# A change to a kernel

A Trainium2 kernel in Tile for eight cores. Each change is traced through the code before it is run; then its result is given, and at the end why.

## The inputs

From the reference program:

~~~python
D_MODEL = 1024
BATCH = 1
SEQ = 1024
DEPTH = 2
CHUNK = 64
LEFT_CHUNKS = 8
BAND = LEFT_CHUNKS + 1
ATTN_HEAD_DIM = 64
ATTN_HEADS = D_MODEL // ATTN_HEAD_DIM
MAX_REL = 256
DN_HEAD_DIM = 128
DN_HEADS = D_MODEL // DN_HEAD_DIM
DN_WIDTH = DN_HEADS * DN_HEAD_DIM
CONV_K = 4
D_FF = 4 * D_MODEL
EPS = 1e-6
N_MIXERS = 2
N_ATTN_LAYERS = (DEPTH + 1) // 2
N_DN_LAYERS = DEPTH // 2
kernel_name = "hybrid_chunk_attn_gated_deltanet_encoder"
_drawn_inputs = setup_float32
def setup_float32(seed: int = 0) -> dict:
    key = jax.random.key(0)
    ks = jax.random.split(key, 18)
    f32 = jnp.float32
    def nrm(k, shape, fan_in, gain=1.0):
        return jax.random.normal(k, shape, f32) * (gain * fan_in ** -0.5)
    def gains(k, shape):
        return 1.0 + 0.02 * jax.random.normal(k, shape, f32)
    NA, NB = N_ATTN_LAYERS, N_DN_LAYERS
    x = jax.random.normal(ks[0], (BATCH, SEQ, D_MODEL), f32)
    attn_norm = gains(ks[1], (NA, D_MODEL))
    attn_w_qkv = nrm(ks[2], (NA, D_MODEL, 3 * D_MODEL), D_MODEL)
    attn_rel_bias = 0.1 * jax.random.normal(ks[3], (NA, ATTN_HEADS, 2 * MAX_REL + 1), f32)
    attn_w_o = nrm(ks[4], (NA, D_MODEL, D_MODEL), D_MODEL)
    dn_norm = gains(ks[5], (NB, D_MODEL))
    dn_w_in = nrm(ks[6], (NB, D_MODEL, 4 * DN_WIDTH + 2 * DN_HEADS), D_MODEL)
    dn_conv_w = nrm(ks[7], (NB, CONV_K, 3 * DN_WIDTH), CONV_K)
    dn_a_log = jnp.log(jax.random.uniform(ks[8], (NB, DN_HEADS), f32, 1.0, 16.0))
    dt = jnp.exp(jax.random.uniform(ks[9], (NB, DN_HEADS), f32,
                                    math.log(1e-3), math.log(1e-1)))
    dn_dt_bias = dt + jnp.log(-jnp.expm1(-dt))
    dn_head_norm = gains(ks[10], (NB, DN_HEAD_DIM))
    dn_w_o = nrm(ks[11], (NB, DN_WIDTH, D_MODEL), DN_WIDTH)
    mlp_norm = gains(ks[12], (DEPTH, D_MODEL))
    mlp_w_up = nrm(ks[13], (DEPTH, D_MODEL, D_FF), D_MODEL)
    mlp_w_down = nrm(ks[14], (DEPTH, D_FF, D_MODEL), D_FF, gain=0.5)
    final_norm = gains(ks[15], (D_MODEL,))
    return {"x": x, "attn_norm": attn_norm, "attn_w_qkv": attn_w_qkv,
            "attn_rel_bias": attn_rel_bias, "attn_w_o": attn_w_o,
            "dn_norm": dn_norm, "dn_w_in": dn_w_in, "dn_conv_w": dn_conv_w,
            "dn_a_log": dn_a_log, "dn_dt_bias": dn_dt_bias, "dn_head_norm": dn_head_norm,
            "dn_w_o": dn_w_o, "mlp_norm": mlp_norm, "mlp_w_up": mlp_w_up,
            "mlp_w_down": mlp_w_down, "final_norm": final_norm}
def setup_float32(seed=0):
    import zlib
    import numpy as np
    out = dict(_drawn_inputs(seed))
    spreads = {}
    factors = {'attn_norm': 8.0,
     'attn_rel_bias': 5.131,
     'dn_norm': 3.475,
     'dn_head_norm': 16.223,
     'mlp_norm': 3.303,
     'final_norm': 8.173}
    for name, (base, spread) in spreads.items():
        noise = np.random.default_rng([zlib.crc32(name.encode()), seed]).standard_normal(out[name].shape)
        drawn = base * np.exp(spread * noise) if base else spread * noise
        out[name] = __import__('jax').numpy.asarray(drawn.astype(out[name].dtype))
    for name, factor in factors.items():
        out[name] = (out[name] * factor).astype(out[name].dtype)
    return out
def setup_inputs():
    return {k: jnp.asarray(v).astype(jnp.bfloat16) for k, v in setup_float32(0).items()}
~~~

## The kernel

This version passes the check below. Parts that the changes do not touch are left out, as marked.

~~~python
import random
import concourse.bass as bass
import concourse.tile as tile
from concourse import mybir
_N = 8
_AX = ("core_a", "core_b", "hbm")
BF = mybir.dt.bfloat16
F16 = mybir.dt.float16
F32 = mybir.dt.float32
AF = mybir.ActivationFunctionType
ALU = mybir.AluOpType
X = mybir.AxisListType.X
NEG = -1.0e30
EPS = 1e-6
def input_shard_spec():
    return {
        "attn_rel_bias": (None, _AX, None),
        "dn_a_log": (None, _AX),
        "dn_dt_bias": (None, _AX),
    }
def kernel(tc, ins, outs):
    nc = tc.nc
    out = outs[0]
    pid = nc.sync.partition_id()
    P = 128
    GROUPS = [list(range(_N))]
    x_in = ins["x"][0]
    wqkv_in = ins["attn_w_qkv"][0]
    win_in = ins["dn_w_in"][0]
    RING = 10
    cpool = tc.alloc_tile_pool(name="const", bufs=1)
    wpool = tc.alloc_tile_pool(name="wring", bufs=RING)
    def ctile(shape, dt, name, bufs=1, tag=None):
        return cpool.tile(shape, dt, name=name, tag=tag or name, bufs=bufs)
    nc.scalar.preload_act_table_set("natural_log_exp_and_others")
    last_dma = [None]
    def wload(kind, layer, c):
        t = wpool.tile([P, 4096], BF, name="wchunk", tag="wchunk")
        if kind == "din":
            src = win_in[:, c * 512:(c + 1) * 512].rearrange("(b p) n -> p b n", p=P)
            v = t[:].rearrange("p (b n) -> p b n", b=8)
        elif kind == "up":
            src = ins["mlp_w_up"][layer][:, c * 512:(c + 1) * 512].rearrange("(b p) n -> p b n", p=P)
            v = t[:].rearrange("p (b n) -> p b n", b=8)
        elif kind == "down":
            src = ins["mlp_w_down"][layer][c * 512:(c + 1) * 512, :].rearrange("(f p) n -> p f n", p=P)
            v = t[:].rearrange("p (f n) -> p f n", f=4)
        elif kind == "wo":
            src = ins["attn_w_o"][0][c * 512:(c + 1) * 512, :].rearrange("(f p) n -> p f n", p=P)
            v = t[:].rearrange("p (f n) -> p f n", f=4)
        else:
            src = ins["dn_w_o"][0][c * 512:(c + 1) * 512, :].rearrange("(f p) n -> p f n", p=P)
            v = t[:].rearrange("p (f n) -> p f n", f=4)
        last_dma[0] = nc.sync.dma_start(out=v, in_=src)
        return v
# ... lines 56 to 71 left out
    ap_ = tc.alloc_tile_pool(name="attn", bufs=1)
    def atile(shape, dt, name, bufs=1):
        return ap_.tile(shape, dt, name=name, tag=name, bufs=bufs)
    pa = tc.alloc_tile_pool(name="psA", bufs=1, space=bass.MemoryType.PSUM)
    def pstile(shape, dt, tag, bufs):
        return pa.tile(shape, dt, name=tag, tag=tag, bufs=bufs)
    def warm(ps, rhs, n):
        for _ in range(n):
            nc.tensor.matmul(ps, lhsT=warmB[:, 0:P], rhs=rhs, start=True, stop=True)
    x_sb = [None] * 8
    wq_raw = atile([P, 3, 8, P], BF, "wq_raw")
    def load_x(t):
        x_sb[t] = ap_.tile([P, 1024], BF, name="x%d" % t, tag="x", bufs=4)
        nc.sync.dma_start(out=x_sb[t][:], in_=x_in[t * P:(t + 1) * P, :])
    def load_wq(w):
        nc.sync.dma_start(out=wq_raw[:, w, :, :],
                          in_=wqkv_in[:, bass.ds(pid * P + w * 1024, P)].rearrange("(b p) n -> p b n", p=P))
# ... lines 89 to 94 left out
    def load_bias():
        for h in range(2):
            src = relsb[0:1, h, 129:130]
            src = bass.AP(tensor=src.tensor, offset=src.offset, ap=[list(src.ap[0]), [1, P], [1, 640]])
            nc.sync.dma_start(out=Fb[:, h, :], in_=src)
        nc.gpsimd.memset(Fb[0:64, :, 0:64], NEG)
        nc.gpsimd.memset(Fb[64:128, :, 576:640], NEG)
# ... lines 102 to 116 left out
    for w in range(3):
        nc.sync.dma_start(out=rows[25 + 4 * w:29 + 4 * w, :], in_=cw_in[:, bass.ds(pid * P + w * 1024, P)])
    x_own = ctile([P, 1024], BF, "x_own", tag="snd3")
    nc.sync.dma_start(out=x_own[:], in_=x_in[bass.ds(pid * P, P), :])
    wab = ctile([P, 8, 16], BF, "wab")
    ab2 = ctile([P, 2], BF, "ab2")
    wf = ctile([P, 1024], BF, "wf")
    wo_t = [wload("wo", 0, c) for c in range(2)]
    with nc.allow_non_contiguous_dma(reason="narrow columns"):
        nc.sync.dma_start(out=wab[:], in_=win_in[:, 4096:4112].rearrange("(b p) n -> p b n", p=P))
    nc.sync.dma_start(out=ab2[:, 0:1], in_=ins["dn_a_log"][0:1, :].partition_broadcast(P))
    nc.sync.dma_start(out=ab2[:, 1:2], in_=ins["dn_dt_bias"][0:1, :].partition_broadcast(P))
    up_t = {0: [wload("up", 0, c) for c in range(RING - 2)]}
    nc.sync.dma_start(out=wf[:], in_=ins["final_norm"][:].partition_broadcast(P))
    vecA = ctile([P, 8], F32, "vecA")
    vecs = ctile([P, 48], F32, "vecs")
    wq = atile([P, 3, 8, P], F16, "wq")
    hT = [atile([P, 8, 512], BF, "hT%d" % i) for i in range(2)]
    qpad = [[atile([P, 512], F16, "qp%d%d" % (h, i)) for i in range(2)] for h in range(2)]
    kT = atile([P, 1024], F16, "kT")
    V = atile([P, 8, P], F16, "V")
# ... lines 138 to 142 left out
    rs8 = atile([P, 8], F32, "rs8")
    sa = _Sched({"m": 4, "s": 2, "Sn": 4, "Pm": 5, "PT": 4, "ot": 3, "junk": 1, "D": 1})
    op = sa.op
    MM = 0.513e-3
    at = {}
    def a_square(t):
        junk = atile([P, 1024], BF, "junk", 1)
        nc.scalar.activation(out=junk[:], in_=x_sb[t][:], func=AF.Square, accum_out=ssq[:, t:t + 1])
    def a_flip(t):
        at["x", t] = pstile([P, 8, P], BF, "m", 4)
        for b in range(8):
            nc.tensor.transpose(at["x", t][:, b, :], x_sb[t][:, b * P:(b + 1) * P], identB[:])
    def a_vec():
        at["v"] = pstile([P, 1024], BF, "m", 4)
        nc.tensor.transpose(at["v"][:, 0:8], rowsA[:], identB[0:8, 0:8])
    def a_fold(w):
        (nc.gpsimd if w == 2 else nc.vector).tensor_tensor(
            out=wq[:, w, :, :], in0=wq_raw[:, w, :, :], in1=vecA[:].unsqueeze(2).to_broadcast([P, 8, P]), op=ALU.mult)
    def a_warm(n):
        if n == 0:
            at["warm"] = pstile([P, 512], F32, "m", 4)
        for _ in range(2):
            nc.tensor.matmul(at["warm"][:], lhsT=warmB[:, 0:P], rhs=warmB[:], start=True, stop=True)
    XR = [3.9, 4.8, 7.7, 8.5, 10.9, 11.7, 12.5, 13.3]
    WR = {1: 6.95, 0: 10.0, 2: 15.2}
# ... lines 168 to 171 left out
    op("DVE", 0.11, lambda: nc.vector.tensor_copy(vecA[:], at["v"][:, 0:8]), ["vp"], ["vecA"], [("m", "vp")])
# ... lines 173 to 177 left out
        op("DVE", 0.6, lambda t=t: nc.vector.tensor_copy(hT[t // 4][:, :, (t % 4) * P:(t % 4 + 1) * P], at["x", t][:]),
           [("xf", t)], [("hT", t)], [("m", "xf", t)])
    def a_D(i):
        at["D", i] = atile([P, 4, P], F32, "D", 1)
        (nc.gpsimd if i else nc.vector).tensor_tensor(
            out=at["D", i][:], in0=identF[:].unsqueeze(1).to_broadcast([P, 4, P]),
            in1=rs8[:, 4 * i:4 * i + 4].unsqueeze(2).to_broadcast([P, 4, P]), op=ALU.mult)
    def a_rbm(i):
        at["rbp", i] = pstile([P, 512], F32, "m", 4)
        nc.tensor.matmul(at["rbp", i][:], lhsT=onesF[:], rhs=at["D", i][:].rearrange("p a b -> p (a b)"), start=True,
                         stop=True)
    def a_rbc(i):
        at["rb", i] = atile([P, 512], F32, "rb%d" % i)
        nc.scalar.copy(at["rb", i][:], at["rbp", i][:])
    def a_proj(i, w, hh):
        if hh == 0:
            at["pj", i, w] = pstile([P, 512], F32, "m", 4)
        for b in range(4 * hh, 4 * hh + 4):
            nc.tensor.matmul(at["pj", i, w][:], lhsT=wq[:, w, b, :], rhs=hT[i][:, b, :], start=(b == 0), stop=(b == 7))
    def a_q(i, h):
        sl = slice(64 * h, 64 * h + 64)
        nc.vector.scalar_tensor_tensor(out=qpad[h][i][sl, :], in0=at["pj", i, 0][sl, :], scalar=0.125,
                                       in1=at["rb", i][sl, :], op0=ALU.mult, op1=ALU.mult)
    def a_v(t):
        i, t4 = t // 4, t % 4
        if t4 % 2 == 0:
            at["vp", t // 2] = pstile([P, 2, P], F32, "m", 4)
        for b in range(8):
            nc.tensor.matmul(at["vp", t // 2][:, t % 2, :], lhsT=hT[i][:, b, t4 * P:(t4 + 1) * P], rhs=wq[:, 2, b, :],
                             start=(b == 0), stop=(b == 7))
# ... lines 208 to 221 left out
        op("DVE", 0.6, lambda i=i: nc.vector.tensor_tensor(out=kT[:, i * 512:(i + 1) * 512], in0=at["pj", i, 1][:],
                                                           in1=at["rb", i][:], op=ALU.mult),
           [("pj", i, 1, 1), ("rb", i)], [("kT", i)], [("m", "pj", i, 1)])
# ... lines 225 to 231 left out
    def a_score(t, h):
        kb0 = max(0, t - 4)
        n = t - kb0 + 1
        if t < 4:
            if h == 0:
                at["S2", t] = pstile([P, 1024], F32, "s", 2)
            S = at["S", t, h] = at["S2", t][:, 512 * h:512 * h + 512]
        else:
            S = at["S", t, h] = pstile([P, 1024], F32, "s", 2)
# ... lines 241 to 244 left out
    def a_bias(t, h, n):
        at["Sn", t, h] = atile([P, 640], F32, "Sn", 4)
        at["nm", t, h] = atile([P, 1], F32, "nm", 8)
        nc.vector.tensor_tensor_reduce(out=at["Sn", t, h][:, 0:n * P], in0=at["S", t, h][:, 0:n * P],
                                       in1=Fb[:, h, n * P - 1::-1], scale=-1.0, scalar=3.0e38, op0=ALU.add, op1=ALU.min,
                                       accum_out=at["nm", t, h][:])
    def a_exp(t, h, n):
        at["Pm", t, h] = atile([P, 640], F16, "Pm", 5)
        at["rsum", t, h] = atile([P, 1], F32, "rsum", 8)
        nc.scalar.activation(out=at["Pm", t, h][:, 0:n * P], in_=at["Sn", t, h][:, 0:n * P], func=AF.Exp,
                             bias=at["nm", t, h][:], scale=-1.0, accum_out=at["rsum", t, h][:])
    def a_rec(t, h):
        at["rr", t, h] = atile([P, 1], F32, "rr", 8)
        nc.vector.reciprocal(at["rr", t, h][:], at["rsum", t, h][:])
    def a_pflip(t, h, n):
        at["tp", t, h] = pstile([P, 8, P], F16, "m", 4)
        for i in range(n):
            nc.tensor.transpose(at["tp", t, h][:, i, :], at["Pm", t, h][:, i * P:(i + 1) * P], identH[:])
    def a_pcopy(t, h, n):
        at["PT", t, h] = atile([P, 5, P], F16, "PT", 4)
        nc.vector.tensor_copy(at["PT", t, h][:, 0:n, :], at["tp", t, h][:, 0:n, :])
    def a_val(t, h, n):
        kb0 = max(0, t - 4)
        if h == 0:
            at["o", t] = pstile([P, 2, 64], F32, "m", 4)
        for i in range(n):
            nc.tensor.matmul(at["o", t][:, h, :], lhsT=at["PT", t, h][:, i, :], rhs=V[:, kb0 + i, h * 64:h * 64 + 64],
                             start=(i == 0), stop=(i == n - 1))
    def a_norm(t, h):
        if ("ok", t) not in at:
            at["ok", t] = atile([P, P], BF, "o_tok", 3)
        nc.scalar.mul(at["ok", t][:, h * 64:h * 64 + 64], at["o", t][:, h, :], at["rr", t, h][:])
    def a_oflip(t):
        at["of", t] = pstile([P, P], BF, "m", 4)
        nc.tensor.transpose(at["of", t][:], at["ok", t][:], identB[:])
    for t in range(8):
        n = t - max(0, t - 4) + 1
        for h in range(2):
            u = (t, h)
            SB = ("s", t) if t < 4 else ("s",) + u
# ... lines 285 to 300 left out
        op("DVE", 0.13, lambda t=t: nc.vector.tensor_copy(o_all[:, t * P:(t + 1) * P], at["of", t][:]), [("of", t)],
           [("oa", t)], [("m", "w", "of", t)])
    ENG = mybir.EngineType
    with tc.manual_schedule(engines={ENG.PE, ENG.Activation, ENG.DVE, ENG.Pool}):
        sa.run(3000); print("ATEND", sa.end)
    def vec_rest():
        vps = pstile([P, 1024], BF, "m", 4)
        nc.tensor.transpose(vps[:, 0:37], rows[0:37, :], identB[0:37, 0:37])
        nc.vector.tensor_copy(vecs[:, 0:37], vps[:, 0:37])
# ... lines 310 to 318 left out
    for w in range(3):
        for j in range(4):
            nc.gpsimd.tensor_scalar(out=cdiag[:, w, j, :], in0=identF[:], scalar1=vecs[:, 25 + 4 * w + j:26 + 4 * w + j],
                                    scalar2=1.0, op0=ALU.mult, op1=ALU.mult)
    pa.release()
    ap_.release()
    def a2a(dst, src):
        with tc.collective(replica_groups=GROUPS, shared_outs=[dst], sems=1) as cc:
            (recv,) = cc.sems
            cc.remote_dma_broadcast_einops(dst, src, remote_sem=recv, rearrange="R p (S t) -> S p R t")
            return cc.wait_inc(recv, 16, acquire=[dst])
    oT = ctile([P, 8, P], BF, "oT", tag="snd0")
    a2a(oT[:], o_all[:])
    pb = tc.alloc_tile_pool(name="psB", bufs=8, space=bass.MemoryType.PSUM, reuse_waits="tile")
    def bank(shape=None, dt=F32):
        return pb.tile(shape or [P, 512], dt, name="bk", tag="bk", bufs=8)
    wps = bank()
    warm(wps[:], o_all[:, 512:1024], 8)
    def out_proj(wt, oT_, resT, vm, nm_):
        xnT = ctile([P, 8, P], F32, nm_ + "T")
# ... lines 339 to 352 left out
        return xnT, xwT, sq
    def mlp_up(layer, xwT, r2=None):
        aT = ctile([P, 32, P], BF, "aT")
        for c in range(8):
            if c >= len(up_t[layer]):
                up_t[layer].append(wload("up", layer, c))
            wt = up_t[layer][c]
            ps = bank([P, 4, P])
            for f in range(4):
                for b in range(8):
                    nc.tensor.matmul(ps[:, f, :], lhsT=wt[:, b, f * P:(f + 1) * P], rhs=xwT[:, b, :],
                                     start=(b == 0), stop=(b == 7))
            r = ctile([P, 4, P], BF, "relu", 3)
            nc.scalar.activation(out=r[:], in_=ps[:], func=AF.Relu)
            r_ = r
            if r2 is not None:
                r_ = ctile([P, 4, P], BF, "relu2", 2)
                nc.gpsimd.tensor_tensor(out=r_[:], in0=r[:], in1=r2[:].unsqueeze(1).to_broadcast([P, 4, P]),
                                        op=ALU.mult)
            nc.vector.tensor_tensor(out=aT[:, c * 4:(c + 1) * 4, :], in0=r[:], in1=r_[:], op=ALU.mult)
        return aT
# ... lines 374 to 376 left out
        nc.tensor.matmul(ssp[:], lhsT=onesB[:], rhs=sq1[:, b, :], start=(b == 0), stop=(b == 7))
    r2 = ctile([P, P], F32, "r2")
    nc.vector.tensor_scalar(out=r2[:], in0=ssp[:], scalar1=1.0 / 1024, scalar2=EPS, op0=ALU.mult, op1=ALU.add)
    nc.vector.reciprocal(r2[:], r2[:])
    aT = mlp_up(0, x1w, r2)
    yb = [bank([P, 4, P]) for _ in range(2)]
    dts_ = [wload("down", 0, c) for c in range(8)]
    order = [(c, f, cb) for c in range(6) for f in range(4) for cb in range(8)]
    order += [(c, f, qd * 2 + cb) for qd in range(4) for c in (6, 7) for f in range(4) for cb in range(2)]
    for (c, f, cb) in order:
        ff = c * 4 + f
        nc.tensor.matmul(yb[cb // 4][:, cb % 4, :], lhsT=dts_[c][:, f, cb * P:(cb + 1) * P], rhs=aT[:, ff, :],
                         start=(ff == 0 and cb % 4 == 0), stop=(ff == 31), skip_group_check=True)
    din_t = {c: wload("din", 0, c) for c in (2, 3, 0, 1, 4, 5, 6, 7)}
    dp = tc.alloc_tile_pool(name="dn", bufs=1, reuse_waits="tile")
    def dtile(shape, dt, name, bufs=1):
        return dp.tile(shape, dt, name=name, tag=name, bufs=bufs)
    jge = dtile([P, P], BF, "jge")
    nc.gpsimd.memset(jge[:], 1.0)
    nc.gpsimd.affine_select(out=jge[:], in_=jge[:], compare_op=ALU.is_ge, fill=0.0, base=0, pattern=[[1, P]],
                            channel_multiplier=-1)
    jgt = dtile([P, P], BF, "jgt")
# ... lines 399 to 402 left out
    nc.gpsimd.memset(mcap[:], 0.0)
    nc.gpsimd.affine_select(out=mcap[:], in_=mcap[:], compare_op=ALU.is_ge, fill=NEG, base=0, pattern=[[1, P]],
                            channel_multiplier=-1)
    lm = dtile([P, 7, P], BF, "lm")
# ... lines 407 to 430 left out
    zT = dtile([P, 1024], BF, "zT")
    ab = dtile([P, 8, 2], F32, "ab")
# ... lines 433 to 446 left out
    nc.scalar.activation(out=nega[:], in_=abf[:, 0:1], func=AF.Exp)
    nc.vector.tensor_scalar(out=nega[:], in0=nega[:], scalar1=-1.0, scalar2=None, op0=ALU.mult)
    G = 4
    T = 256
    o_dn = ctile([P, 1024], BF, "o_dn", tag="snd1")
    W2 = [P, 2, P]
    env = {}
    sch = _Sched({"m": 8})
    op = sch.op
    MM = 0.513e-3
    def ts(eng, out_, in_, s1, op0, s2=None, op1=None):
        kw = {} if op1 is None else {"op1": op1}
        eng.tensor_scalar(out=out_, in0=in_, scalar1=s1, scalar2=s2, op0=op0, **kw)
    def stt(out_, in0, s, in1, op0, op1):
        nc.vector.scalar_tensor_tensor(out=out_, in0=in0, scalar=s, in1=in1, op0=op0, op1=op1)
    def tt(eng, out_, in0, in1, op_):
        eng.tensor_tensor(out=out_, in0=in0, in1=in1, op=op_)
    x2T = ctile([P, 8, P], F32, "x2T")
    sq2 = ctile([P, 8, P], BF, "x1sq")
    x2w = ctile([P, 8, P], BF, "x2w", tag="x1w")
    rd = ctile([P, P], F32, "rd")
    rdc = ctile([P, 1], F32, "rdc")
    for qd in range(4):
# ... lines 470 to 477 left out
    def ssq_row():
        env["sr"] = bank([P, 132])
        for b in range(8):
            nc.tensor.matmul(env["sr"][:, 0:P], lhsT=onesB[:], rhs=sq2[:, b, :], start=(b == 0), stop=(b == 7))
        for b in range(8):
            nc.tensor.matmul(env["sr"][:, P:P + 1], lhsT=sq2[:, b, :], rhs=onesB[:, 0:1], start=(b == 0), stop=(b == 7))
# ... lines 484 to 490 left out
    snd = [ctile([P, 1024], BF, "snd%d" % w) for w in range(4)]
    sab = ctile([P, 16], F32, "sab")
    X2W = [("x2w", q_) for q_ in range(4)]
    def ab_mm():
        env["ab"] = bank([P, 16])
        for b in range(8):
            nc.tensor.matmul(env["ab"][:], lhsT=x2w[:, b, :], rhs=wab[:, b, :], start=(b == 0), stop=(b == 7))
    op("PE", 0.5, ab_mm, X2W, ["abp"], ["ab"])
    op("DVE", 0.1, lambda: ts(nc.vector, sab[:].rearrange("p (s t) -> p t s", t=2),
                              env["ab"][:].rearrange("p (t s) -> p t s", t=2), rdc[:], ALU.mult), ["abp", "rdc"], ["sab"],
       ["ab"])
    def send(i, dst, src):
        cc.remote_dma_broadcast_einops(dst, src, remote_sem=cc.sems[i], rearrange="R p (S t) -> S p R t")
        env["arrived"] = cc.wait_inc(cc.sems[i], 16, acquire=[dst])
    def proj(w, hf, h4):
        if h4 == 0:
            env["pj", w, hf] = bank([P, 4, P])
        for b in range(8):
            nc.tensor.matmul(env["pj", w, hf][:, h4, :], lhsT=din_t[2 * w + hf][:, b, h4 * P:(h4 + 1) * P],
                             rhs=x2w[:, b, :], start=(b == 0), stop=(b == 7))
    op("NET", 1.6, lambda: send(4, ab[:], sab[:]), ["sab"], ["abs"])
    dsts = [p_[:, 32:1056].rearrange("p (r t) -> p r t", r=8) for p_ in pr] + [zT[:].rearrange("p (r t) -> p r t", r=8)]
    prev = []
    for w in (1, 0, 2, 3):
        for hf in range(2):
            for h4 in range(4):
                op("PE", 8 * P * MM, lambda w=w, hf=hf, h4=h4: proj(w, hf, h4), (prev or X2W), [("pj", w, hf, h4)],
                   [("pj", w, hf)])
                prev = [("pj", w, hf, h4)]
            op("DVE", 0.6, lambda w=w, hf=hf: tt(nc.vector, snd[w][:, hf * 512:(hf + 1) * 512].rearrange("p (a t) -> p a t", a=4),
                                                 env["pj", w, hf][:], rd[:].unsqueeze(1).to_broadcast([P, 4, P]), ALU.mult),
               [("pj", w, hf, 3), "rd"], [("snd", w, hf)], [("pj", w, hf)])
        op("NET", 1.8, lambda w=w: send(w, dsts[w], snd[w][:]), [("snd", w, 0), ("snd", w, 1)], [("rx", w)])
    op("DVE", 0.13, lambda: ts(nc.vector, av[:], ab[:, :, 0], abf[:, 1:2], ALU.add), ["abs"], ["av"])
    op("DVE", 0.08, lambda: stt(aneg[:], av[:], -1.0, av[:], ALU.mult, ALU.min), ["av"], ["an"])
    op("ACT", 0.1, lambda: nc.scalar.activation(out=aneg[:], in_=aneg[:], func=AF.Exp), ["an"], ["an1"])
    op("ACT", 0.1, lambda: nc.scalar.activation(out=aneg[:], in_=aneg[:], func=AF.Ln, bias=1.0), ["an1"], ["an2"])
    op("DVE", 0.08, lambda: stt(av[:], av[:], 0.0, aneg[:], ALU.max, ALU.add), ["an2", "av"], ["sp"])
    op("DVE", 0.13, lambda: ts(nc.vector, g[:], av[:], nega[:], ALU.mult), ["sp"], ["g"])
    op("ACT", 0.1, lambda: nc.scalar.activation(out=beta[:], in_=ab[:, :, 1], func=AF.Exp, scale=-1.0), ["abs"], ["b0"])
    op("DVE", 0.07, lambda: ts(nc.vector, beta[:], beta[:], 1.0, ALU.add), ["b0"], ["b1"])
    op("DVE", 0.12, lambda: nc.vector.reciprocal(beta[:], beta[:]), ["b1"], ["beta"])
    def gcum():
        env["gp"] = bank([P, 512])
        nc.tensor.matmul(env["gp"][:, 0:8], lhsT=utF[:], rhs=g[:], start=True, stop=True)
    op("PE", 0.1, gcum, ["g"], ["gp"], ["gp"])
    op("DVE", 0.07, lambda: nc.vector.tensor_copy(gcc[:], env["gp"][:, 0:8]), ["gp"], ["gcc"], ["gp"])
    op("ACT", 0.1, lambda: nc.scalar.activation(out=egc[:], in_=gcc[:], func=AF.Exp), ["gcc"], ["egc"])
    for hf in range(2):
        sl = slice(hf * 4, hf * 4 + 4)
        def grow(hf=hf):
            ps = env["gr", hf] = bank([P, 4, P])
            for k in range(4):
                nc.tensor.matmul(ps[:, k, :], lhsT=g[:, 4 * hf + k:4 * hf + k + 1].to_broadcast([P, P]), rhs=utF[:],
                                 start=True, stop=True)
        def gdif(k, hf=hf):
            if k == 0:
                env["dif", hf] = ctile([P, 4, P], F32, "dif%d" % hf, tag=("xT", "x1T")[hf])
            stt(env["dif", hf][:, k, :], env["gr", hf][:, k, :], gcc[:, 4 * hf + k:4 * hf + k + 1], mcap[:],
                ALU.subtract, ALU.min)
# ... lines 551 to 554 left out
        op("DVE", 0.07, lambda hf=hf, sl=sl: nc.vector.tensor_copy(gl[:, sl], env["gr", hf][:, :, P - 1]), [("gr", hf)],
           [("gl", hf)], [("gr", hf)])
# ... lines 557 to 563 left out
    def group(gi):
        ch = slice(2 * gi, 2 * gi + 2)
        hf = gi // 2
        e = {}
        K = lambda *a: (gi,) + a
        def conv(w):
            e["c", w] = bank([P, T])
            for j in range(4):
                nc.tensor.matmul(e["c", w][:], lhsT=cdiag[:, w, j, :], rhs=pr[w][:, 29 + gi * T + j:29 + gi * T + j + T],
                                 start=(j == 0), stop=(j == 3))
        def tanh(w):
            e["th", w] = dtile([P, T], BF, "th", 4)
            nc.scalar.activation(out=e["th", w][:], in_=e["c", w][:], func=AF.Tanh, scale=0.5)
        def silu(w):
            e["s", w] = dtile([P, T], BF, "s2_%d" % w, 4)
            stt(e["s", w][:], e["th", w][:], 1.0, e["c", w][:], ALU.add, ALU.mult)
        def square(w):
            e["q", w] = dtile([P, T], BF, "sqr%d" % w, 3)
            nc.scalar.square(e["q", w][:], e["s", w][:])
        for w in (1, 0, 2):
            op("PE", 4 * T * MM, lambda w=w: conv(w), [("rx", w)], [K("c", w)], [K("c", w)])
            op("ACT", 0.26, lambda w=w: tanh(w), [K("c", w), "an2", "b0"], [K("th", w)], [K("c", w)])
            op("DVE", 0.34, lambda w=w: silu(w), [K("th", w)], [K("s", w)], [K("c", w)])
            if w < 2:
                op("ACT", 0.31, lambda w=w: square(w), [K("s", w)], [K("q", w)])
        def ssum():
            e["sk"] = bank([P, 4])
            for w in (1, 0):
                for k in range(2):
                    nc.tensor.matmul(e["sk"][:, w * 2 + k:w * 2 + k + 1], lhsT=e["q", w][:, k * P:(k + 1) * P],
                                     rhs=onesB[:, 0:1], start=True, stop=True)
            for n_ in ("skh", "r2c", "srt"):
                e[n_] = dtile([P, 4], F32, n_, 4)
            for n_ in ("sc", "nsc", "vsc", "fq", "so", "fo"):
                e[n_] = dtile([P, 2], F32, n_, 4)
        op("PE", 0.2, ssum, [K("q", 0), K("q", 1)], [K("sk")], [K("sk")])
        op("DVE", 0.07, lambda: ts(nc.vector, e["skh"][:], e["sk"][:], 4 * EPS, ALU.add), [K("sk")], [K("skh")], [K("sk")])
        op("DVE", 0.09, lambda: nc.vector.reciprocal(e["r2c"][:], e["skh"][:]), [K("skh")], [K("r2c")])
        op("DVE", 0.07, lambda: tt(nc.vector, e["sc"][:], beta[:, ch], e["r2c"][:, 2:4], ALU.mult), [K("r2c"), "beta"],
           [K("sc")])
        op("POOL", 0.98, lambda: tt(nc.gpsimd, e["srt"][:], e["skh"][:], half[:, 0:4], ALU.pow), [K("skh")], [K("srt")])
        op("DVE", 0.07, lambda: ts(nc.vector, e["nsc"][:], e["sc"][:], -1.0, ALU.mult), [K("sc")], [K("nsc")])
        op("DVE", 0.07, lambda: ts(nc.vector, e["vsc"][:], e["srt"][:, 2:4], 0.5, ALU.mult), [K("srt")], [K("vsc")])
        op("DVE", 0.07, lambda: stt(e["fq"][:], e["srt"][:, 0:2], DNS, e["r2c"][:, 0:2], ALU.mult, ALU.mult), [K("srt")],
           [K("fq")])
        def gram(q):
            w = 1 - q
            e["g", q] = bank(W2)
            for k in range(2):
                ksl = slice(k * P, (k + 1) * P)
                nc.tensor.matmul(e["g", q][:, k, :], lhsT=e["s", 1][:, ksl], rhs=e["s", w][:, ksl], start=True, stop=True)
        def nmul(k):
            if k == 0:
                e["NT"] = dtile(W2, BF, "NT", 4)
            stt(e["NT"][:, k, :], e["g", 0][:, k, :], e["sc"][:, k:k + 1], dti[:, 2 * gi + k, :], ALU.mult, ALU.mult)
        def qkmul():
            e["qkT"] = dtile(W2, BF, "qkT", 4)
            tt(nc.vector, e["qkT"][:], e["g", 1][:], dti[:, ch, :], ALU.mult)
        def mtmul():
            e["mt"] = dtile(W2, BF, "mt", 4)
            tt(nc.vector, e["mt"][:], e["NT"][:], lm[:, 0, :].unsqueeze(1).to_broadcast(W2), ALU.mult)
        def ysub():
            e["Y"] = dtile(W2, BF, "Y", 4)
            tt(nc.vector, e["Y"][:], identB[:].unsqueeze(1).to_broadcast(W2), e["mt"][:], ALU.subtract)
        def ctmul(l):
            e["ct", l] = dtile(W2, BF, "ct%d" % l, 4)
            tt(nc.gpsimd, e["ct", l][:], e["NT"][:], lm[:, l, :].unsqueeze(1).to_broadcast(W2), ALU.mult)
# ... lines 631 to 640 left out
        def xflip():
            e["xt"] = bank(W2, BF)
            for k in range(2):
                nc.tensor.transpose(e["xt"][:, k, :], e["Y"][:, k, :], identB[:])
        def xcopy():
            e["X"] = dtile(W2, BF, "X", 4)
            nc.vector.tensor_copy(e["X"][:], e["xt"][:])
        op("PE", 2 * P * MM, xflip, [K("Y", 0)], [K("xt")], [K("xt")])
        op("DVE", 0.2, xcopy, [K("xt")], [K("X", 0)], [K("xt")])
        def tflip():
            e["tk"] = bank([P, 4, P], BF)
            e["rhs"] = dtile([P, 2, 2 * P], BF, "rhs", 4)
            e["kd"] = dtile(W2, BF, "kd", 4)
            for k in range(2):
                nc.tensor.transpose(e["tk"][:, k, :], e["s", 2][:, k * P:(k + 1) * P], identB[:])
                nc.tensor.transpose(e["tk"][:, 2 + k, :], e["s", 1][:, k * P:(k + 1) * P], identB[:])
# ... lines 657 to 665 left out
        def qegm():
            e["qeg"] = dtile(W2, BF, "qeg", 4)
            tt(nc.gpsimd, e["qeg"][:], e["s", 0][:].rearrange("p (c t) -> p c t", c=2), egr[:, ch, :], ALU.mult)
        def eglm():
            e["eglI"] = dtile(W2, BF, "eglI", 4)
            tt(nc.gpsimd, e["eglI"][:], identB[:].unsqueeze(1).to_broadcast(W2), egl[:, ch].unsqueeze(2).to_broadcast(W2),
               ALU.mult)
        op("POOL", 0.62, qegm, [K("s", 0), ("egr", hf)], [K("qeg")])
        op("POOL", 0.57, eglm, ["egl"], [K("eglI")])
        def lev_a(l):
            e["ta", l] = bank(W2)
            for k in range(2):
                nc.tensor.matmul(e["ta", l][:, k, :], lhsT=e["ct", l][:, k, :], rhs=e["X"][:, k, :], start=True, stop=True)
        def lev_c(l):
            e["T", l] = dtile(W2, BF, "T1", 8)
            nc.scalar.copy(e["T", l][:], e["ta", l][:])
        def lev_b(l):
            b = 1 << l
            ps = e["tb", l] = bank([P, 2, 2, 64])
            Y, T1 = e["Y"], e["T", l]
            for k in range(2):
                if l < 6:
                    rv = T1[:, k, :].rearrange("p (n two b) -> p n two b", two=2, b=b)[:, :, 0, :]
                    nc.tensor.matmul(ps[:, 0, k, :].rearrange("p (n b) -> p n b", b=b), lhsT=Y[:, k, :], rhs=rv,
                                     start=True, stop=True)
                rv = Y[:, k, :].rearrange("p (n two b) -> p n two b", two=2, b=b)[:, :, 1, :]
                nc.tensor.matmul(ps[:, 1, k, :].rearrange("p (n b) -> p n b", b=b), lhsT=T1[:, k, :], rhs=rv,
                                 start=True, stop=True)
        def lev_s(l, y):
            b = 1 << l
            t_ = (e["Y"] if y else e["X"])[:].rearrange("p c (n two b) -> p (c n) two b", two=2, b=b)[:, :, y, :]
            tt(nc.vector, t_, t_, e["tb", l][:, y, :, :].rearrange("p c (n b) -> p (c n) b", b=b), ALU.subtract)
        for l in range(1, 7):
            op("PE", 2 * P * MM, lambda l=l: lev_a(l), [K("X", l - 1), K("ct", l)], [K("ta", l)], [K("ta", l)])
            op("ACT", 0.26, lambda l=l: lev_c(l), [K("ta", l)], [K("T", l)], [K("ta", l)])
            op("PE", 2 * P * MM, lambda l=l: lev_b(l), [K("T", l), K("Y", l - 1)], [K("tb", l)], [K("tb", l)])
            if l < 6:
                op("DVE", 0.2, lambda l=l: lev_s(l, 0), [K("tb", l), K("X", l - 1)], [K("X", l)], [K("tb", l)])
            op("DVE", 0.2, lambda l=l: lev_s(l, 1), [K("tb", l)], [K("Y", l)], [K("tb", l)])
        def uwmm():
            e["up"] = bank([P, 2, 2 * P])
            e["uw"] = dtile([P, 2, 2 * P], BF, "uw", 4)
            for k in range(2):
                nc.tensor.matmul(e["up"][:, k, :], lhsT=e["Y"][:, k, :], rhs=e["rhs"][:, k, :], start=True, stop=True)
        op("PE", 4 * P * MM, uwmm, [K("Y", 6)] + [K(n_, k) for n_ in ("rv", "rk") for k in range(2)], [K("up")], [K("up")])
        for k in range(2):
            op("ACT", 0.25, lambda k=k: nc.scalar.mul(e["uw"][:, k, P:2 * P], e["up"][:, k, P:2 * P], e["nsc"][:, k:k + 1]),
               [K("up"), K("nsc")], [K("w", k)], [K("up")])
            op("DVE", 0.26, lambda k=k: ts(nc.vector, e["uw"][:, k, 0:P], e["up"][:, k, 0:P], e["sc"][:, k:k + 1], ALU.mult),
               [K("up")], [K("u", k)], [K("up")])
        def aqmm(q):
            ps = e["aq", q] = bank(W2)
            if q == 0:
                e["AQ"] = dtile([P, 2, 2, P], BF, "AQ", 4)
            for k in range(2):
                nc.tensor.matmul(ps[:, k, :], lhsT=identB[:], rhs=(e["qeg"] if q else e["eglI"])[:, k, :], start=True,
                                 stop=False)
                nc.tensor.matmul(ps[:, k, :], lhsT=e["uw"][:, k, P:2 * P], rhs=(e["qkT"] if q else e["kd"])[:, k, :],
                                 start=False, stop=True)
        op("PE", 4 * P * MM, lambda: aqmm(0), [K("w", 0), K("w", 1), K("eglI"), K("kd", 0), K("kd", 1)], [K("aq", 0)],
           [K("aq", 0)])
        op("DVE", 0.33, lambda: nc.vector.tensor_copy(e["AQ"][:, 0], e["aq", 0][:]), [K("aq", 0)], [K("A")], [K("aq", 0)])
        op("PE", 4 * P * MM, lambda: aqmm(1), [K("aq", 0), K("qeg"), K("qkT")], [K("aq", 1)], [K("aq", 1)])
        op("ACT", 0.26, lambda: nc.scalar.copy(e["AQ"][:, 1], e["aq", 1][:]), [K("aq", 1)], [K("Q")], [K("aq", 1)])
        def smm(k):
            c = 2 * gi + k
            ps = env["sp", c] = bank([P, P])
            nc.tensor.matmul(ps[:], lhsT=e["kd"][:, k, :], rhs=e["uw"][:, k, 0:P], start=True, stop=(c == 0))
            if c > 0:
                nc.tensor.matmul(ps[:], lhsT=e["AQ"][:, 0, k, :], rhs=env["S", c - 1][:], start=False, stop=True)
        def scopy(c):
            env["S", c] = dtile([P, P], BF, "St", 8)
            nc.vector.tensor_copy(env["S", c][:], env["sp", c][:])
        def omm(k):
            c = 2 * gi + k
            if k == 0:
                e["ob"] = bank(W2)
            nc.tensor.matmul(e["ob"][:, k, :], lhsT=e["qkT"][:, k, :], rhs=e["uw"][:, k, 0:P], start=True, stop=(c == 0))
            if c > 0:
                nc.tensor.matmul(e["ob"][:, k, :], lhsT=e["AQ"][:, 1, k, :], rhs=env["S", c - 1][:], start=False, stop=True)
        def osq(k):
            jk = dtile([P, P], BF, "jk", 2)
            nc.scalar.activation(out=jk[:], in_=e["ob"][:, k, :], func=AF.Square, accum_out=e["so"][:, k:k + 1])
# ... lines 749 to 758 left out
        def norm_():
            tt(nc.vector, e["so"][:], e["so"][:], e["fq"][:], ALU.mult)
            tt(nc.vector, e["so"][:], e["so"][:], e["fq"][:], ALU.mult)
            ts(nc.vector, e["so"][:], e["so"][:], 1.0 / 128, ALU.mult, EPS, ALU.add)
        def scale_o(k):
            e["og", k] = dtile([P, P], BF, "og", 4)
            nc.scalar.mul(e["og", k][:], e["ob"][:, k, :], e["fo"][:, k:k + 1])
        def oflip(k):
            if k == 0:
                e["ot"] = bank(W2, BF)
            nc.tensor.transpose(e["ot"][:, k, :], e["og", k][:], identB[:])
        op("DVE", 0.6, norm_, [K("so", 0), K("so", 1), K("fq")], [K("so2")])
        op("POOL", 0.98, lambda: tt(nc.gpsimd, e["so"][:], e["so"][:], mhalf[:, 0:2], ALU.pow), [K("so2")], [K("so3")])
        op("DVE", 0.07, lambda: stt(e["fo"][:], e["so"][:], 0.5, e["fq"][:], ALU.mult, ALU.mult), [K("so3")], [K("fo")])
        for k in range(2):
            op("ACT", 0.25, lambda k=k: scale_o(k), [K("fo")] + ([K("og", 0)] if k else []), [K("og", k)], [K("ob")])
            op("PE", P * MM, lambda k=k: oflip(k), [K("og", k)] + ([K("ot", 0)] if k else []), [K("ot", k)], [K("ot")])
        tsl = slice(gi * T, (gi + 1) * T)
        op("DVE", 0.34, lambda: stt(o_dn[:, tsl].rearrange("p (c t) -> p c t", c=2), e["ot"][:], v_hn,
                                    zT[:, tsl].rearrange("p (c t) -> p c t", c=2), ALU.mult, ALU.mult),
           [K("ot", 0), K("ot", 1), ("z", gi)], [K("done")], [K("ot")])
        def ztanh():
            e["zt"] = dtile([P, T], BF, "zt", 2)
            nc.scalar.activation(out=e["zt"][:], in_=zT[:, tsl], func=AF.Tanh, scale=0.5)
        op("ACT", 0.26, ztanh, [("rx", 3), "an2", "b0"], [K("zt")])
        op("DVE", 0.34, lambda: stt(zT[:, tsl], e["zt"][:], 1.0, zT[:, tsl], ALU.add, ALU.mult), [K("zt")], [("z", gi)])
    for gi in range(G):
        group(gi)
    ENG = mybir.EngineType
    with tc.collective(replica_groups=GROUPS, shared_outs=[t[:] for t in pr] + [zT[:], ab[:]], sems=5) as cc:
        with tc.manual_schedule(engines={ENG.PE, ENG.Activation, ENG.DVE, ENG.Pool}):
            sch.run(600); print("DNEND", sch.end)
    def wload_late(*a):
        t = wload(*a)
        tc.add_manual_dep(last_dma[0].ins, env["arrived"].ins.name,
                          mybir.DependencyInfo(mybir.DependencyClass.Sync, mybir.DependencyReason.DATA),
                          reason="exchanges first")
        return t
    wo2 = [wload_late("wo2", 0, c) for c in range(2)]
    up_t[1] = [wload_late("up", 1, c) for c in range(RING - 2)]
# ... lines 799 to 838 left out
    fp = tc.alloc_tile_pool(name="fin", bufs=1)
    every = [fp.tile([P, 8, 512], BF, name="every%d" % i) for i in range(2)]
# ... lines 841 to 850 left out
    for g_ in range(2):
        nc.sync.dma_start(out=out[0, :, g_ * 512:(g_ + 1) * 512].rearrange("(r p) f -> p r f", p=P), in_=every[g_][:])
    fp.release()
    pb.release()
    wpool.release()
    cpool.release()
DNS = 128.0 ** -0.5
class _Sched:
    SAME = {"PE": 0.0, "ACT": 0.12, "DVE": 0.12, "POOL": 0.12}
    def __init__(self, banks, cross=0.17):
        self.ops, self.writer, self.banks, self.cross = [], {}, banks, cross
    def op(self, eng, cost, fn, r, w, banks=(), ready=0.0):
        n = dict(i=len(self.ops), eng=eng, cost=cost, fn=fn, r=list(r), w=list(w), banks=list(banks), ready=ready)
        self.ops.append(n)
        for k in w:
            self.writer[k] = n
    def plan(self, prio):
        ops = self.ops
        left = {b: len(u) for b, u in self.users.items()}
        bank_end = dict.fromkeys(left, 0.0)
        open_, slots = set(), {c: [0.0] * n for c, n in self.banks.items()}
        cls = lambda b: b[0] if isinstance(b, tuple) and b[0] in slots else "m"
        free, order, t_of = {}, [], {}
        wait = [len(n["deps"]) for n in ops]
        est = [n["ready"] for n in ops]
        avail = [n["i"] for n in ops if not n["deps"]]
        while len(order) < len(ops):
            best, bt = None, 0.0
# ... lines 879 to 920 left out
    def run(self, tries=1):
        ops, self.users = self.ops, {}
        for n in ops:
            n["deps"] = list({self.writer[k]["i"]: self.writer[k] for k in n["r"]}.values())
            n["succ"] = []
            for b in n["banks"]:
                self.users.setdefault(b, []).append(n)
        for u in self.users.values():
            for n in u[1:]:
                if u[0] not in n["deps"]:
                    n["deps"].append(u[0])
        for n in ops:
            for d in n["deps"]:
                d["succ"].append(n)
        def tail(n):
            if "tail" not in n:
                n["tail"] = n["cost"] + max([tail(s) + self.cross for s in n["succ"]], default=0.0)
            return n["tail"]
        base = [tail(n) for n in ops]
        rng = random.Random(1)
        self.end, order, prio = None, None, base
        for k in range(tries):
            p = prio if k == 0 else [v + rng.uniform(-1, 1) * rng.choice((0, 0, 2, 6)) for v in prio]
            e, o = self.plan(p)
            if e is not None and (self.end is None or e < self.end):
                self.end, order, prio = e, o, p
        assert order is not None, "no free buffer"
        for i in order:
            ops[i]["fn"]()
~~~

## The check

Each version is built for the chip and then run in the instruction-level simulator with its race detector on. The run must end, and the outputs must be finite and agree with the reference within bounds. A version can fail by a data race, a semaphore race, a deadlock, NaN or inf, wrong values, a read of memory that it has not written, or a refusal by the build. The simulator fills memory that was never written with NaN and refuses most reads of bytes that still belong to an earlier tile. Tile gives a tile its slot at its first write; tiles of one tag take their slots in the order in which the code first writes them, while other ready work may be reordered; a deadlock over slots is found when the kernel is built.

## Change 1, to the kernel above

~~~diff
--- before.py
+++ after.py
@@ -34,8 +34,8 @@
         return cpool.tile(shape, dt, name=name, tag=tag or name, bufs=bufs)
     nc.scalar.preload_act_table_set("natural_log_exp_and_others")
     last_dma = [None]
-    def wload(kind, layer, c):
-        t = wpool.tile([P, 4096], BF, name="wchunk", tag="wchunk")
+    def wload(kind, layer, c, pool=None):
+        t = (pool or wpool).tile([P, 4096], BF, name="wchunk", tag="wchunk")
         if kind == "din":
             src = win_in[:, c * 512:(c + 1) * 512].rearrange("(b p) n -> p b n", p=P)
             v = t[:].rearrange("p (b n) -> p b n", b=8)
@@ -126,8 +126,7 @@
         nc.sync.dma_start(out=wab[:], in_=win_in[:, 4096:4112].rearrange("(b p) n -> p b n", p=P))
     nc.sync.dma_start(out=ab2[:, 0:1], in_=ins["dn_a_log"][0:1, :].partition_broadcast(P))
     nc.sync.dma_start(out=ab2[:, 1:2], in_=ins["dn_dt_bias"][0:1, :].partition_broadcast(P))
-    up_t = {0: [wload("up", 0, c) for c in range(RING - 2)]}
-    nc.sync.dma_start(out=wf[:], in_=ins["final_norm"][:].partition_broadcast(P))
+    up_t = {0: [wload("up", 0, c) for c in range(RING - 3)]}
     vecA = ctile([P, 8], F32, "vecA")
     vecs = ctile([P, 48], F32, "vecs")
     wq = atile([P, 3, 8, P], F16, "wq")
@@ -329,6 +328,9 @@
             return cc.wait_inc(recv, 16, acquire=[dst])
     oT = ctile([P, 8, P], BF, "oT", tag="snd0")
     a2a(oT[:], o_all[:])
+    wx = tc.alloc_tile_pool(name="wx", bufs=9, reuse_waits="tile")
+    up_t[0].append(wload("up", 0, 7, wx))
+    dts_ = [wload("down", 0, c, wx) for c in range(8)]
     pb = tc.alloc_tile_pool(name="psB", bufs=8, space=bass.MemoryType.PSUM, reuse_waits="tile")
     def bank(shape=None, dt=F32):
         return pb.tile(shape or [P, 512], dt, name="bk", tag="bk", bufs=8)
@@ -380,7 +382,6 @@
     nc.vector.reciprocal(r2[:], r2[:])
     aT = mlp_up(0, x1w, r2)
     yb = [bank([P, 4, P]) for _ in range(2)]
-    dts_ = [wload("down", 0, c) for c in range(8)]
     order = [(c, f, cb) for c in range(6) for f in range(4) for cb in range(8)]
     order += [(c, f, qd * 2 + cb) for qd in range(4) for c in (6, 7) for f in range(4) for cb in range(2)]
     for (c, f, cb) in order:
@@ -388,6 +389,8 @@
         nc.tensor.matmul(yb[cb // 4][:, cb % 4, :], lhsT=dts_[c][:, f, cb * P:(cb + 1) * P], rhs=aT[:, ff, :],
                          start=(ff == 0 and cb % 4 == 0), stop=(ff == 31), skip_group_check=True)
     din_t = {c: wload("din", 0, c) for c in (2, 3, 0, 1, 4, 5, 6, 7)}
+    nc.sync.dma_start(out=wf[:], in_=ins["final_norm"][:].partition_broadcast(P))
+    wx.release()
     dp = tc.alloc_tile_pool(name="dn", bufs=1, reuse_waits="tile")
     def dtile(shape, dt, name, bufs=1):
         return dp.tile(shape, dt, name=name, tag=name, bufs=bufs)
@@ -508,19 +511,22 @@
         for b in range(8):
             nc.tensor.matmul(env["pj", w, hf][:, h4, :], lhsT=din_t[2 * w + hf][:, b, h4 * P:(h4 + 1) * P],
                              rhs=x2w[:, b, :], start=(b == 0), stop=(b == 7))
-    op("NET", 1.6, lambda: send(4, ab[:], sab[:]), ["sab"], ["abs"])
+    def exchange(i, dst, src, r, w):
+        op("NET", 0.75, lambda: send(i, dst, src), r, [("tx", i)], ready=9.0, bonus=100)
+        op(("LINK", i), 1.3, lambda: None, [("tx", i)], [w])
+    exchange(4, ab[:], sab[:], ["sab"], "abs")
     dsts = [p_[:, 32:1056].rearrange("p (r t) -> p r t", r=8) for p_ in pr] + [zT[:].rearrange("p (r t) -> p r t", r=8)]
     prev = []
     for w in (1, 0, 2, 3):
         for hf in range(2):
             for h4 in range(4):
                 op("PE", 8 * P * MM, lambda w=w, hf=hf, h4=h4: proj(w, hf, h4), (prev or X2W), [("pj", w, hf, h4)],
-                   [("pj", w, hf)])
+                   [("pj", w, hf)], ready=max(0.0, 3.2 * ((1, 0, 2, 3).index(w) * 2 + hf) - 12.0), bonus=100)
                 prev = [("pj", w, hf, h4)]
             op("DVE", 0.6, lambda w=w, hf=hf: tt(nc.vector, snd[w][:, hf * 512:(hf + 1) * 512].rearrange("p (a t) -> p a t", a=4),
                                                  env["pj", w, hf][:], rd[:].unsqueeze(1).to_broadcast([P, 4, P]), ALU.mult),
-               [("pj", w, hf, 3), "rd"], [("snd", w, hf)], [("pj", w, hf)])
-        op("NET", 1.8, lambda w=w: send(w, dsts[w], snd[w][:]), [("snd", w, 0), ("snd", w, 1)], [("rx", w)])
+               [("pj", w, hf, 3), "rd"], [("snd", w, hf)], [("pj", w, hf)], bonus=100)
+        exchange(w, dsts[w], snd[w][:], [("snd", w, 0), ("snd", w, 1)], ("rx", w))
     op("DVE", 0.13, lambda: ts(nc.vector, av[:], ab[:, :, 0], abf[:, 1:2], ALU.add), ["abs"], ["av"])
     op("DVE", 0.08, lambda: stt(aneg[:], av[:], -1.0, av[:], ALU.mult, ALU.min), ["av"], ["an"])
     op("ACT", 0.1, lambda: nc.scalar.activation(out=aneg[:], in_=aneg[:], func=AF.Exp), ["an"], ["an1"])
@@ -859,8 +865,8 @@
     SAME = {"PE": 0.0, "ACT": 0.12, "DVE": 0.12, "POOL": 0.12}
     def __init__(self, banks, cross=0.17):
         self.ops, self.writer, self.banks, self.cross = [], {}, banks, cross
-    def op(self, eng, cost, fn, r, w, banks=(), ready=0.0):
-        n = dict(i=len(self.ops), eng=eng, cost=cost, fn=fn, r=list(r), w=list(w), banks=list(banks), ready=ready)
+    def op(self, eng, cost, fn, r, w, banks=(), ready=0.0, bonus=0.0):
+        n = dict(i=len(self.ops), eng=eng, cost=cost, fn=fn, r=list(r), w=list(w), banks=list(banks), ready=ready, bonus=bonus)
         self.ops.append(n)
         for k in w:
             self.writer[k] = n
@@ -936,7 +942,7 @@
             if "tail" not in n:
                 n["tail"] = n["cost"] + max([tail(s) + self.cross for s in n["succ"]], default=0.0)
             return n["tail"]
-        base = [tail(n) for n in ops]
+        base = [tail(n) + n["bonus"] for n in ops]
         rng = random.Random(1)
         self.end, order, prio = None, None, base
         for k in range(tries):
~~~

### Trace

1. Hunks in order.
- `wload` gains `pool=None` and takes its tile from `(pool or wpool)`, tag "wchunk", 8192 bytes per partition.
- `up_t[0]` preloads RING-3 = 7 chunks, and the `wf` load leaves this spot.
- After the attention all-to-all, pool `wx` (9 buffers, SBUF) opens. It receives up chunk 7 and the eight `dts_`.
- The old `dts_` line goes.
- After the `din` loads, `wf` is loaded and `wx.release()` precedes `dn`.
- Each exchange becomes a NET op with key ("tx", i) plus a ("LINK", i) op carrying the old key. Projections get `ready` and `bonus`.
- `_Sched.op` stores `bonus`, and `base` adds it.

2. Does the up list stay complete? Seven entries come from the ring, c = 0..6. `up_t[0].append(wload("up", 0, 7, wx))` adds index 7. In `mlp_up`, `c >= len(up_t[layer])` is 7 >= 8 at the last trip, so no further load occurs. Index 7 holds columns 3584:4096, as before.

3. The ring of 10, by hand. wo takes slots 0 and 1; up 0..6 take 2..8; the first din (c=2) takes slot 9. The other seven din take 0..6, that is wo 0, wo 1 and up 0..4. wo2 takes 7 and 8 (up 5, 6). The eight late up chunks take 9, 0, ..., 6, the old din slots. Is any old tile read after its slot must be handed on? wo is read in `out_proj` (partly left out), whose call lies before `mlp_up`. Up is read in `mlp_up(0, ...)`, above the din loads. din is read by `proj`, run before `wload_late`. No cycle arises: every reader precedes the refill in the code.

4. Does `wx` hold what it must? Nine tiles, nine buffers, so no slot is reused. `dts_` is read in the `yb` loop, c 0..7, all above `wx.release()`. Up 7 is read in `mlp_up`, also above.

5. Does `wx` fit? It needs 9 * 8192 = 73728 bytes, beside `cpool` and `wpool`. At its opening the attention pool has been released by `ap_.release()`. Printed attention tiles, nm, rsum and rr aside: x 8192, wq_raw 6144, wq 6144, hT 16384, qp 4096, kT 2048, V 2048, D 2048, rb 4096, Sn 10240, Pm 6400, PT 5120, junk 2048, o_tok 768. The sum is 75776, before rs8, ssq and the omitted tiles. The attention pool stood beside the same two pools in the version that builds, so 73728 bytes fit. `dn` opens after `wx` is gone, at the place it had.

6. The bytes of `wx` were attention tiles. What orders the new DMA writes after the old reads? `reuse_waits="tile"` on `wx` names the same mode that `dn` used over the same area, and Tile derives the semaphores. What do these DMAs wait for? Attention work on PE, ACT, DVE and Pool. Everything that work loads through `nc.sync` is written earlier in the code. The queue then carries the nine loads, and no earlier load stands behind them.

7. Is `o_all` or another live tile in the released area? `warm(wps[:], o_all[:, 512:1024], 8)` and `a2a(oT[:], o_all[:])` stood after the release already, and `oT` is a `ctile`. The declaration of `o_all` is left out, but its use after the release makes it likely that it lies outside that pool.

8. `dn` now covers bytes that the down matmuls read. `jge` memset on Pool must wait for the earlier reads of its own bytes. Could it block the `relu2` multiply on Pool, which the matmuls need? The `relu2` op is written earlier in `mlp_up` and is outside manual scheduling; the memset is not ready until the `wx` readers of its own bytes finish, and the scheduler can place a ready `relu2` before it. The loop order matches the dependence, and the suspicion falls.

9. Remote writes land in `pr`, `zT` and `ab` of peers. Could a peer write over `dts_` still being read, if these lie in `dn`? `shared_outs=[t[:] for t in pr] + [zT[:], ab[:]]` declares them to the collective, so its readiness depends on those tiles' slots. The data sent also comes from x2w; but each peer's own readiness must come from the declared outputs, which Tile tracks. `zT` is a `dtile`, so the case is real, and that declaration is what orders it.

10. `wx.release()` happens while `pb`, opened later, stays open. `pb` is in PSUM, `wx` in SBUF. Among SBUF pools printed, `wx` is the last opened, since `dp` follows the release. Different memories need no common stack. The Trainium skill does not say how pools are nested.

11. `wf`: who reads it between the old and the new place? No printed line does. It holds `final_norm` broadcast over partitions, which belongs to the last stage. Lines 799 to 850 are partly left out. The tile has its own tag, so the late first write disturbs no slot. The DMA is written behind the din loads, and the matmuls that most of those wait for need no `wf`.

12. Exchange split. `send` sets `env["arrived"]` and calls `wait_inc` inside the NET op. The LINK function is `lambda: None`. For w = 1: NET reads ("snd",1,0) and ("snd",1,1), writes ("tx",1); LINK reads ("tx",1), writes ("rx",1); `conv(1)` reads ("rx",1). So conv is still emitted after the send and its acquire. For 4: LINK writes "abs", read by `av` and `beta`. All keys have writers. Late binding? `i`, `dst`, `src` are parameters, so each lambda keeps its own.

13. Semaphores: `send` uses `cc.sems[i]`, i in 0..4, each used once and waited to 16; `sems=5` is unchanged. A different order of sends cannot mix increments. All cores run one program from `random.Random(1)`, so the order is the same everywhere.

14. Does the planner accept tuple engines and `ready`? `plan` is partly left out. `est` starts from `n["ready"]` and `free` is a dict, so ("LINK", 4) can be a key; "NET" was already absent from `SAME`. Bonus is kept out of `tail`, so tails do not inflate. Projections have ready times 0, 0, 0, 0, 0.8, 4, 7.2, 10.4 us. Bank counting "m": 8 still governs, and a failed plan is retried 600 times. Dependencies still order every emission.

15. PSUM, LDWEIGHTS operands and flags are unchanged: `start=(ff == 0 and cb % 4 == 0)` gives one clearing matmul per `yb` bank, as the Trainium skill's PSUM page asks for groups that share a bank.

16. `env["arrived"]` is the last send emitted; `wload_late` only needs an instruction already written, and five exist.

17. Weighing: the riskiest new access is the `wx` DMA over the attention bytes, followed by `dn` and remote writes over `wx`. `reuse_waits="tile"` and `shared_outs` close both. The remaining doubt lies in the left-out `plan` and the late `wf`. No fault was found, and a pass is forecast.

Verdict before the run: it passes the check (chance of passing: 77 in 100).

### Result

The version deadlocked.

~~~text
concourse.bass_interp.DeadlockException: Deadlock detected!
Tile zt_2212 (needed by I-2213, InstActivation from kernel.py::788) is waiting for a slot of tag 'zt' (without tag= or offset=, a tile's tag is its name) of pool 'dn' (bufs=2); all of that tag's slots are held by zt_2180, zt_2202.
Tile wchunk_3371 (needed by I-3372, InstDMACopy from kernel.py::54) is waiting for a slot of tag 'wchunk' (without tag= or offset=, a tile's tag is its name) of pool 'wring' (bufs=10); all of that tag's slots are held by wchunk_2944, wchunk_2946, wchunk_2948, wchunk_2950, wchunk_2952, wchunk_2954, wchunk_2956, wchunk_2958, wchunk_2960, wchunk_2962.
If the tiles on a line above must be live at the same time, raise bufs= for their tag or give some of them another tag.
Core 0, ins I-2216, InstActivation from kernel.py::788 deadlocked waiting for instruction I-2213, InstActivation from kernel.py::788 to start in instruction I-2216
Core 0, ins I-2220, InstActivation from kernel.py::565 deadlocked waiting for instruction I-2216, InstActivation from kernel.py::788 to start in instruction I-2220
Core 0, ins I-2231, InstActivation from kernel.py::588 deadlocked waiting for instruction I-2220, InstActivation from kernel.py::565 to start in instruction I-2231
Core 0, ins I-2239, InstActivation from kernel.py::588 deadlocked waiting for instruction I-2231, InstActivation from kernel.py::588 to start in instruction I-2239
Core 0, ins I-2257, InstMatmult from kernel.py::599 deadlocked waiting for instruction I-2231, InstActivation from kernel.py::588 to complete in instruction I-2257
Core 0, ins I-2258, InstMatmult from kernel.py::599 deadlocked waiting for instruction I-2231, InstActivation from kernel.py::588 to complete in instruction I-2258
Core 0, ins I-2258, InstMatmult from kernel.py::599 deadlocked waiting for instruction I-2257, InstMatmult from kernel.py::599 to start in instruction I-2258
[cut]
~~~

## Trying a fix

Tile zt_2212, first written by I-2213, is refused because zt_2180 and zt_2202 hold both slots of "zt". `ztanh` writes one such tile for each of four groups; a slot returns only after the DVE product into `zT` has read it. `sch` counts only `"m": 8`, so a third `ztanh` may be placed before a reader of the first two. The `bonus` and `ready` terms changed the order that used to avoid this. Under `manual_schedule` ACT then stops: I-2216, I-2220, I-2231 queue behind, and PE's I-2257 waits for I-2231. The rest is cut; a reader likely stands behind this work. The "wchunk" line is likely only late weights behind it. The planner must count slots, as `sa` does for "Sn" and "Pm"; that costs no SBUF. "th", both "sqr" tags and "og" also have fewer slots than tiles and need it.

~~~diff
--- before.py
+++ after.py
@@ -455,5 +455,5 @@
     W2 = [P, 2, P]
     env = {}
-    sch = _Sched({"m": 8})
+    sch = _Sched({"m": 8, "th": 4, "sqr0": 3, "sqr1": 3, "og": 4, "zt": 2})
     op = sch.op
     MM = 0.513e-3
@@ -589,8 +589,8 @@
         for w in (1, 0, 2):
             op("PE", 4 * T * MM, lambda w=w: conv(w), [("rx", w)], [K("c", w)], [K("c", w)])
-            op("ACT", 0.26, lambda w=w: tanh(w), [K("c", w), "an2", "b0"], [K("th", w)], [K("c", w)])
-            op("DVE", 0.34, lambda w=w: silu(w), [K("th", w)], [K("s", w)], [K("c", w)])
+            op("ACT", 0.26, lambda w=w: tanh(w), [K("c", w), "an2", "b0"], [K("th", w)], [K("c", w), ("th", gi, w)])
+            op("DVE", 0.34, lambda w=w: silu(w), [K("th", w)], [K("s", w)], [K("c", w), ("th", gi, w)])
             if w < 2:
-                op("ACT", 0.31, lambda w=w: square(w), [K("s", w)], [K("q", w)])
+                op("ACT", 0.31, lambda w=w: square(w), [K("s", w)], [K("q", w)], [("sqr%d" % w, gi)])
         def ssum():
             e["sk"] = bank([P, 4])
@@ -603,5 +603,5 @@
             for n_ in ("sc", "nsc", "vsc", "fq", "so", "fo"):
                 e[n_] = dtile([P, 2], F32, n_, 4)
-        op("PE", 0.2, ssum, [K("q", 0), K("q", 1)], [K("sk")], [K("sk")])
+        op("PE", 0.2, ssum, [K("q", 0), K("q", 1)], [K("sk")], [K("sk"), ("sqr0", gi), ("sqr1", gi)])
         op("DVE", 0.07, lambda: ts(nc.vector, e["skh"][:], e["sk"][:], 4 * EPS, ALU.add), [K("sk")], [K("skh")], [K("sk")])
         op("DVE", 0.09, lambda: nc.vector.reciprocal(e["r2c"][:], e["skh"][:]), [K("skh")], [K("r2c")])
@@ -778,6 +778,8 @@
         op("DVE", 0.07, lambda: stt(e["fo"][:], e["so"][:], 0.5, e["fq"][:], ALU.mult, ALU.mult), [K("so3")], [K("fo")])
         for k in range(2):
-            op("ACT", 0.25, lambda k=k: scale_o(k), [K("fo")] + ([K("og", 0)] if k else []), [K("og", k)], [K("ob")])
-            op("PE", P * MM, lambda k=k: oflip(k), [K("og", k)] + ([K("ot", 0)] if k else []), [K("ot", k)], [K("ot")])
+            op("ACT", 0.25, lambda k=k: scale_o(k), [K("fo")] + ([K("og", 0)] if k else []), [K("og", k)],
+               [K("ob"), ("og", gi, k)])
+            op("PE", P * MM, lambda k=k: oflip(k), [K("og", k)] + ([K("ot", 0)] if k else []), [K("ot", k)],
+               [K("ot"), ("og", gi, k)])
         tsl = slice(gi * T, (gi + 1) * T)
         op("DVE", 0.34, lambda: stt(o_dn[:, tsl].rearrange("p (c t) -> p c t", c=2), e["ot"][:], v_hn,
@@ -787,6 +789,7 @@
             e["zt"] = dtile([P, T], BF, "zt", 2)
             nc.scalar.activation(out=e["zt"][:], in_=zT[:, tsl], func=AF.Tanh, scale=0.5)
-        op("ACT", 0.26, ztanh, [("rx", 3), "an2", "b0"], [K("zt")])
-        op("DVE", 0.34, lambda: stt(zT[:, tsl], e["zt"][:], 1.0, zT[:, tsl], ALU.add, ALU.mult), [K("zt")], [("z", gi)])
+        op("ACT", 0.26, ztanh, [("rx", 3), "an2", "b0"], [K("zt")], [("zt", gi)])
+        op("DVE", 0.34, lambda: stt(zT[:, tsl], e["zt"][:], 1.0, zT[:, tsl], ALU.add, ALU.mult), [K("zt")], [("z", gi)],
+           [("zt", gi)])
     for gi in range(G):
         group(gi)
~~~

The planner may now place a third `ztanh` only after a reader has freed one of two slots, so the emitted order and Tile's slots agree. The same holds for the other four tags, and no tile grows. The new risk is that a plan finds no free buffer in every try, or that the left-out `plan` treats several banks per operation otherwise. Each holder's reader needs little else, so this weighs little; a fault hidden behind the deadlock weighs more. Chance of passing: 80 in 100.

The patched version passed the check.

The pass confirms that counting slots clears the deadlock, though not on a chip, where the patched version was not run. For the check the patch cures the fault; the change stays whole, and only freedom of order is given up. "need it" is unproven for "th", the "sqr" tags and "og": no run tested those counts alone. Nor is it shown that `bonus` and `ready` alone changed the order: the split into NET and LINK operations changed the planned costs too, `plan` is partly left out, and no run separates them. "T1", with 24 tiles in 8 slots, is left uncounted, but `lev_a` needs the X of the level before, so each group holds at most one unread.

## Why change 1 failed

Where a planner fixes each engine's order, a tag with fewer slots than tiles, whose tiles a later operation reads, is safe in every order it may choose only if the planner counts it or if dependencies or another counted tag bound its live tiles. This follows from `manual_schedule` keeping the order in which `run` calls the functions, and from slots being handed out at first writes. Before the change nothing counted "zt" either; only the order then chosen protected it.

On a chip. The build stops while the instructions are being ordered, so no program exists and nothing reaches a chip.

The trace in hindsight. Step 14 went wrong. It says 'Bank counting "m": 8 still governs' and 'Dependencies still order every emission', and took banks and dependencies to cover every limited buffer.

The printed code shows otherwise: `e["zt"] = dtile([P, T], BF, "zt", 2)` is reached four times, and neither of its two ops names a buffer for it. The attention planner, by contrast, declares SBUF tags such as `"Sn": 4` and `"D": 1`. Step 14's 'a failed plan is retried 600 times' is also inexact: `run` makes all 600 tries whether or not a plan fails and keeps the shortest valid one, which guards only what the planner counts. The patched version passes with such counts added and the rest of the change kept.

Steps 3 and 4 counted slots for the weight pools alone; no step counted the `dn` tags under the new order. The ring slots of step 3, the 75776 bytes of step 5 and the ready times of step 14 recount correctly.

Step 17 left a doubt about `plan` but, with the `dn` tags uncounted, put the main risk on the `wx` bytes, which the message does not name.

To carry over. When a change alters the priorities, costs, ready times or operations of a planner that fixes per-engine order, compare every tag's tile count with its `bufs`, and check that each tag with fewer slots than tiles, whose tiles a later operation reads, is a resource the planner counts, or that dependencies or another counted tag bound its live tiles.
